# A change to a kernel

A Trainium2 kernel in Tile. Each change is traced through the code before it is run; then its result is given, and at the end why.

## The inputs

From the reference program:

~~~python
D_MODEL = 2048
BATCH = 1
SEQ = 256
DEPTH = 2
N_MIXERS = 4
HEADS_PER_GROUP = 4
GROUP_WIDTH = D_MODEL // N_MIXERS
HEAD_DIM = GROUP_WIDTH // HEADS_PER_GROUP
MIX_WIDTH = N_MIXERS * GROUP_WIDTH
ROPE_THETA = 10000.0
Q_BLOCK = 128
RET_CHUNK = 128
HGRN_CHUNK = 64
NSA_CMP_LEN = 32
NSA_CMP_STRIDE = 16
NSA_SLC_LEN = 64
NSA_TOPK = 16
NSA_WINDOW = 512
N_MEM = 256
XATTN_HEADS = 4
XATTN_DIM = 128
D_FF = 5632
CONV_WIDTH = 3
NORM_EPS = 1e-6
MASK_VALUE = -1e30
FORCED_SCORE = 1e4
MIN_FORGET = 1e-6
IN_COLS = 12 * GROUP_WIDTH + 6 * HEAD_DIM + 3 * HEADS_PER_GROUP
kernel_name = 'hybrid_parallel_head_groups_decoder'
_drawn_inputs = setup_inputs
def setup_inputs(seed: int = 0) -> dict:
    key = jax.random.key(seed)
    k = jax.random.split(key, 26)
    f32 = jnp.float32
    def normal(kk, shape, scale):
        return jax.random.normal(kk, shape, f32) * scale
    def gain(kk, shape):
        return 1.0 + 0.02 * jax.random.normal(kk, shape, f32)
    L = DEPTH
    XW = XATTN_HEADS * XATTN_DIM
    offset = jax.random.randint(k[2], (BATCH, 1), 0, 1024, dtype=jnp.int32)
    return {
        'x': normal(k[0], (BATCH, SEQ, D_MODEL), 1.0),
        'mem': normal(k[1], (BATCH, N_MEM, D_MODEL), 1.0),
        'positions': offset + jnp.arange(SEQ, dtype=jnp.int32)[None, :],
        'mix_norm': gain(k[3], (L, D_MODEL)),
        'w_in': normal(k[4], (L, D_MODEL, IN_COLS), D_MODEL ** -0.5),
        'ret_norm': gain(k[5], (L, GROUP_WIDTH)),
        'hgrn_lb_logits': normal(k[6], (L, GROUP_WIDTH), 0.5),
        'hgrn_norm': gain(k[7], (L, GROUP_WIDTH)),
        'nsa_pos_k': normal(k[8], (L, NSA_CMP_LEN, HEAD_DIM), 0.1),
        'nsa_pos_v': normal(k[9], (L, NSA_CMP_LEN, HEAD_DIM), 0.1),
        'nsa_w_ck': normal(k[10], (L, NSA_CMP_LEN, HEAD_DIM, HEAD_DIM), (NSA_CMP_LEN * HEAD_DIM) ** -0.5),
        'nsa_w_cv': normal(k[11], (L, NSA_CMP_LEN, HEAD_DIM, HEAD_DIM), (NSA_CMP_LEN * HEAD_DIM) ** -0.5),
        'w_out': normal(k[12], (L, MIX_WIDTH, D_MODEL), MIX_WIDTH ** -0.5),
        'xattn_norm': gain(k[13], (L, D_MODEL)),
        'mem_norm': gain(k[14], (L, D_MODEL)),
        'xattn_wq': normal(k[15], (L, D_MODEL, XW), D_MODEL ** -0.5),
        'xattn_wk': normal(k[16], (L, D_MODEL, XW), D_MODEL ** -0.5),
        'xattn_wv': normal(k[17], (L, D_MODEL, XW), D_MODEL ** -0.5),
        'xattn_wo': normal(k[18], (L, XW, D_MODEL), XW ** -0.5),
        'ffn_norm': gain(k[19], (L, D_MODEL)),
        'ffn_w_up': normal(k[20], (L, D_MODEL, 2 * D_FF), D_MODEL ** -0.5),
        'ffn_conv_w': normal(k[21], (L, CONV_WIDTH, 2 * D_FF), CONV_WIDTH ** -0.5),
        'ffn_conv_b': normal(k[22], (L, 2 * D_FF), 0.01),
        'ffn_w_down': normal(k[23], (L, D_FF, D_MODEL), D_FF ** -0.5),
        'final_norm': gain(k[24], (D_MODEL,)),
    }
def setup_inputs(seed=0):
    import zlib
    import numpy as np
    out = dict(_drawn_inputs(seed))
    spreads = {}
    factors = {'ret_norm': 6.309,
     'hgrn_norm': 6.772,
     'nsa_pos_k': 8.0,
     'xattn_norm': 8.0,
     'mem_norm': 8.0,
     'ffn_norm': 2.743,
     'ffn_conv_b': 5.695,
     'final_norm': 2.84}
    for name, (base, spread) in spreads.items():
        noise = np.random.default_rng([zlib.crc32(name.encode()), seed]).standard_normal(out[name].shape)
        drawn = base * np.exp(spread * noise) if base else spread * noise
        out[name] = jnp.asarray(drawn.astype(out[name].dtype))
    for name, factor in factors.items():
        out[name] = (out[name] * factor).astype(out[name].dtype)
    return out
~~~

## The kernel

This version passes the check below. Parts that the changes do not touch are left out, as marked.

~~~python
import math
from contextlib import ExitStack
import numpy as np
import concourse.bass as bass
import concourse.tile as tile
from concourse import mybir
F32 = mybir.dt.float32
F32R = mybir.dt.float32r
I32 = mybir.dt.int32
U8 = mybir.dt.uint8
AF = mybir.ActivationFunctionType
OP = mybir.AluOpType
AX = mybir.AxisListType
L = 2
S = 256
D = 2048
H = 4
KT = D // 128
FF = 5632
FT = FF // 128
EPS = 1e-6
SCALE = 128 ** -0.5
NEG = -1e30
ROUND = 1.5 * 2.0 ** 23
SEG = {}
# ... lines 26 to 31 left out
IN_GROUPS = (("gq", "B", ("gq",)), ("gf", "A", ("gf",)), ("gi", "A", ("gi",)),
# ... lines 33 to 36 left out
ROUNDS = (8, 8, 8, 6, 6, 8)
CHUNK = [(c * 512, c * 512 + 512) for c in range(4)]
def plan():
    units = []
    def add(name, l, ks, segs):
        units.append((name, l, tuple(ks), tuple(segs)))
    def add_b(name, l, o, first):
        for p, j in PAIR if first else APART:
            add(name, l, range(4 * j, 4 * j + 4), [(o + 256 * p, o + 256 * p + 256)])
    def add_up(l, g, j):
        add("ffn_w_up", l, range(4 * j, 4 * j + 4), [(o + g * 128, o + g * 128 + 128) for o in (0, FF)])
    for l in range(L):
        for _, kind, segs in IN_GROUPS:
# ... lines 50 to 81 left out
def ffn_order():
    order, g0 = [], 0
    down = []
    for n in ROUNDS:
        order += [("up", g, None) for g in (g0, g0 + 1)] if g0 else [("first", 0, None)]
        order += down
        order += [("up", g, None) for g in range(g0 + 2, g0 + n)]
        gs = list(range(g0 // 2, (g0 + n) // 2))
        down = [("down", gs, c) for c in range(4)]
        g0 += n
    order += [("down0", gs[:-1], 0), ("down0", gs[:-1], 1), ("down1", gs[-1:], 0), ("down1", gs[-1:], 1)]
    return order + down[2:]
APART = tuple((p, j) for p in range(2) for j in range(4))
PAIR = ((0, 0), (1, 0), (0, 1), (1, 1), (0, 2), (0, 3), (1, 2), (1, 3))
WO_ORDER = ((0, 0), (1, 0), (0, 1), (1, 1), (2, 0), (2, 1), (3, 0), (3, 1))
OUT_PAIRS = (4, 5, 6, 7, 2, 3, 0, 1)
def pairs(js):
    return [(2 * j, 2 * j + 1) for j in js]
def width(u):
    return len(u[2]) * sum(b - a for a, b in u[3])
PC = {}
_o = 0
for _n, _w in (("mix", 16), ("xattn", 16), ("mem", 16), ("ffn", 16), ("ret", 4), ("hgrn", 4),
               ("cw", 3 * 2 * FT), ("cb", 2 * FT), ("pk", 32), ("pv", 32)):
    PC[_n] = _o
    _o += _w
NPC = _o
def shape_consts():
    f = np.float32
    i = np.arange(128)
    c = {}
    lg = np.log1p(-np.exp2(-5.0 - np.arange(H)))
    rel = (i[None, :] - i[:, None]).astype(np.float64)
    dec = np.zeros((128, H, 2, 128))
    for h in range(H):
        dec[:, h, 0] = np.where(rel >= 0, np.exp(lg[h] * np.maximum(rel, 0)), 0.0)
        dec[:, h, 1] = np.exp(lg[h] * (rel + 128))
    ident = np.eye(128)
    ones = np.ones((128, 128))
    tri = (i[:, None] >= i[None, :]) * 1.0
    T = np.zeros((128, 8, 128))
    M = np.zeros((128, 5, 128), np.float32)
    for n in range(128):
# ... lines 125 to 129 left out
        M[n // 8 * 8:n, 0, n] = 1
        for e, b in enumerate((8, 16, 32, 64)):
            mid = n // (2 * b) * 2 * b + b
            for j in ((1 + e,) if b < 64 else (4, 6)):
# ... lines 134 to 136 left out
                    T[n + 1:mid, j, n] = 1
            if n >= mid:
                M[mid - b:mid, 1 + e, n] = 1
        T[n + 1:, 5, n] = 1
        T[:n + 1, 7, n] = 1
    sbm = np.where(i[:, None] < i[None, :], 0.0, NEG)
    cm = np.concatenate([np.zeros((128, 128)), np.where(i[None, :] > i[:, None], NEG, 0.0)], axis=1)
    last = np.arange(15) * 16 + 31
    ok = np.stack([last[None, :] <= (t * 128 + i)[:, None] for t in range(2)], axis=1)
    inv = (10000.0 ** (-(np.arange(64) / 64))).astype(f)
    half_pi = np.full((128, 1), np.pi / 2)
    parts = [("ident", ident), ("ones", ones), ("inv", np.broadcast_to(inv, (128, 64))), ("hpi", half_pi),
             ("tri", tri), ("dec", dec * SCALE), ("sbm", sbm), ("cm", cm),
             ("sel", (i[:, None] % 32 == np.arange(15)[None, :]) * 1.0), ("cadd", np.where(ok, 0.0, NEG)), ("cmul", ok * 1.0)]
    off, cols = {}, 0
    for n, a in parts:
        w = a.reshape(128, -1).shape[1]
        off[n] = (cols, w)
        cols += w
    big = np.concatenate([a.reshape(128, -1).astype(f) for _, a in parts], axis=1)
    return off, np.ascontiguousarray(big), np.concatenate([T, M], axis=1).astype(f)
TWO_PI = 2 * np.pi
def _center(v):
    r = math.fmod(v, TWO_PI)
    return r - TWO_PI if r > math.pi else r
def _split9(v):
    a = round(v * 512) / 512
    return a, v - a
C1 = _split9(_center(2.0 ** 22))
C0 = _split9(_center(2.0 ** 12))
TP = _split9(TWO_PI)
class Unit:
    __slots__ = ("off", "cols", "nk", "pe", "end", "ks", "raw", "hi", "lo", "at")
def body(ctx, tc, w, x, xt_in, mem, mem_t, pos, consts, masks, pars, lbl, wck, wcv, fnorm, out):
    nc = tc.nc
    AHEAD, HI, LO = 6, 3, 2
    off, _, _ = shape_consts()
    units_w = iter(plan())
    cursor = [0]
    sb = ctx.enter_context(tc.tile_pool(name="sb", bufs=1))
    pp = ctx.enter_context(tc.tile_pool(name="pp", bufs=4, space=bass.MemoryType.PSUM))
    ctx.enter_context(tc.manual_schedule())
    V, A, P, T = nc.vector, nc.scalar, nc.gpsimd, nc.tensor
    count = [0]
    def nm(p):
        count[0] += 1
        return f"{p}{count[0]}"
    def s_tile(shape):
        return sb.tile(shape, F32, name=nm("s"), tag="s", bufs=NS)
    def small(n):
        return sb.tile([128, n], F32, name=nm("m"), tag="m", bufs=32, padded_shape=[128, 16])
    def wk(shape):
        return pp.tile(shape, F32, name=nm("wk"), tag="wk", bufs=4)
    def acc(shape):
        return pp.tile(shape, F32, name=nm("acc"), tag="acc", bufs=4)
    def xt_tile(tag):
        return sb.tile([128, 2, 256], F32R, name=nm(tag), tag=tag, bufs=16)
    def f(ap):
        return ap.bitcast(F32)
    table = [None]
    TABLES = {AF.Exp: "natural_log_exp_and_others", AF.Ln: "natural_log_exp_and_others", AF.Silu: "silu_and_others",
              AF.Sin: "silu_and_others", AF.Sigmoid: "sigmoid_and_others"}
    def load_table(func):
        want = TABLES.get(func, table[0])
        if want != table[0]:
            A.preload_act_table_set(want)
            table[0] = want
    def act(o, i, func, scale=1.0, bias=0.0, accum=None):
        load_table(func)
        if accum is None:
            A.activation(o, i, func, bias=bias, scale=scale)
        else:
            A.activation(o, i, func, bias=bias, scale=scale, accum_out=accum)
    def tt(o, a, b, op):
        V.tensor_tensor(o, a, b, op=op)
    def stt(o, a, s, b, op0, op1):
        V.scalar_tensor_tensor(o, a, s, b, op0=op0, op1=op1)
    def ts(o, a, s1, s2, op0, op1=None):
        if op1 is None:
            V.tensor_scalar(o, a, s1, None, op0=op0)
        else:
            V.tensor_scalar(o, a, s1, s2, op0=op0, op1=op1)
    def hi_part(dst, ps, g=None):
        if g is None:
            A.copy(dst[:, 0, :], ps)
        else:
            act(dst[:, 0, :], ps, AF.Copy, scale=g)
    def lo_part(dst, ps, g=None):
        if g is None:
            tt(dst[:, 1, :], ps, f(dst[:, 0, :]), OP.subtract)
        else:
            stt(dst[:, 1, :], ps, g, f(dst[:, 0, :]), OP.mult, OP.subtract)
    held = [0]
    def bank(shape):
        while held[0] >= 4:
            yield
        held[0] += 1
        return wk(shape)
    def drop():
        held[0] -= 1
    def bc(ap, n):
        return ap[:, None, :].to_broadcast([128, n, ap.shape[-1]])
    ncst = sum(v[1] for v in off.values())
    cst = sb.tile([128, ncst], F32, name="cst", tag="cst")
    msk = sb.tile([128, 5, 128], U8, name="msk", tag="msk")
    seg = sb.tile([128, 1024], F32R, name="seg", tag="seg")
    cmps = sb.tile([128, 2, 128], F32, name="cmps", tag="cmps")
    P.memset(cmps, 0.0)
    def c(n, a=0, b=None):
        o, wd = off[n]
        return cst[:, o + a:o + (wd if b is None else b)]
    ident = c("ident")
    xs = [[sb.tile([128, 512], F32, name=f"x{t}{k}", tag=f"x{t}{k}") for k in range(4)] for t in range(2)]
    par = [sb.tile([128, NPC], F32, name=f"par{l}", tag="par", bufs=2) for l in range(L)]
    posi = sb.tile([128, 2], I32, name="posi", tag="posi")
    early = off["tri"][0]
    nc.sync.dma_start(par[0][:, 0:16], pars[0, :, 0:16])
    def turned(src, k, q):
        r = []
        for p in range(2):
            o = s_tile([128, 2, 256])
            q.dma_start(o, src[2 * k + p].rearrange("p (a b) -> p a b", a=2))
            r.append(o)
        return r
    def more(i):
        if i in (1, 3, 5, 7):
            k = i // 2
            for t in range(2):
                nc.sync.dma_start(xs[t][k], x[t * 128:(t + 1) * 128, k * 512:(k + 1) * 512])
        elif i == 6:
            nc.sync.dma_start(cst[:, 0:early], consts[:, 0:early])
            nc.sync.dma_start(posi, pos.rearrange("b (t p) -> p (b t)", p=128))
        elif i in (14, 16, 18, 20):
            g = (i - 14) // 2
            n = 4 if g < 3 else 1
            stage[g] = s_tile([128, n, 128])
            nc.sync.dma_start(stage[g], masks[:, 4 * g:4 * g + n])
        elif i in (19, 21, 23, 25):
            g = (i - 19) // 2
            j = stage.pop(g)
            if g < 2:
                A.copy(seg[:, 512 * g:512 * g + 512], j.rearrange("p a b -> p (a b)"))
            else:
                n = j.shape[1]
                P.tensor_copy(msk[:, 4 * g - 8:4 * g - 8 + n], j)
        elif i == 26:
            nc.sync.dma_start(par[0][:, 16:], pars[0, :, 16:])
        elif i == 32:
            nc.sync.dma_start(cst[:, early:], consts[:, early:])
        elif i == 100:
            nc.sync.dma_start(par[1], pars[1])
    stage = {}
    def pc(l, n, i):
        o = PC[n] + i
        return par[l][:, o:o + 1]
    tabs = sb.tile([128, 2, 2, 64], F32, name="tabs", tag="tabs")
    rtab = sb.tile([128, 2, 2, 64], F32, name="rtab", tag="rtab")
    front, lanes = [], [[], [], []]
    def start(gen):
        front.append(gen)
    def advance(gen):
        try:
            next(gen)
            return True
        except StopIteration:
            return False
    def staggered(gens, gap):
        live, n = [], 0
        gens = list(gens)
        while live or gens:
            if gens and n % gap == 0:
                live.append(gens.pop(0))
            live[:] = [g for g in live if advance(g)]
            n += 1
            yield
    def tick():
        front[:] = [g for g in front if advance(g)]
        for lane in lanes:
            if lane and not advance(lane[0]):
                lane.pop(0)
    units = []
    def unit(pe, end, ks):
        u = Unit()
        spec = next(units_w)
        u.off, u.nk = cursor[0], len(spec[2])
        u.cols = sum(b - a for a, b in spec[3])
        u.pe, u.end, u.ks = pe, end, ks
        u.raw = u.hi = u.lo = None
        cursor[0] += 128 * u.nk * u.cols
        units.append(u)
    def u_dma(u):
        n = u.nk * u.cols
        u.raw = sb.tile([128, n], F32, name=nm("raw"), tag="raw", bufs=AHEAD - LO + 1, padded_shape=[128, 1024])
        nc.sync.dma_start(u.raw, bass.AP(tensor=w.tensor, offset=u.off, ap=[[n, 128], [1, n]]))
    def u_hi(u):
        n = u.nk * u.cols
        u.hi = sb.tile([128, n], F32R, name=nm("hi"), tag="hi", bufs=HI + 1, padded_shape=[128, 1024])
        A.copy(u.hi, u.raw)
    def u_lo(u):
        n = u.nk * u.cols
        u.lo = sb.tile([128, n], F32R, name=nm("lo"), tag="lo", bufs=LO + 1, padded_shape=[128, 1024])
        tt(u.lo, u.raw, f(u.hi), OP.subtract)
        u.raw = None
    def mm_a(u, ps, xk, kk, n, first, last, rows=(0, 1)):
        hi = u.hi[:, kk * n:(kk + 1) * n]
        lo = u.lo[:, kk * n:(kk + 1) * n]
        for t in rows:
            xh = xk[:, 0, t * 128:(t + 1) * 128]
            xl = xk[:, 1, t * 128:(t + 1) * 128]
            T.matmul(ps[t][:, 0:n], lhsT=xh, rhs=hi, start=first, stop=False)
            T.matmul(ps[t][:, 0:n], lhsT=xh, rhs=lo, start=False, stop=False)
            T.matmul(ps[t][:, 0:n], lhsT=xl, rhs=hi, start=False, stop=last)
    def group_a(src, klists, n, end, st=None, first=True, last=True):
        st = {} if st is None else st
        z = len(klists) - 1
        for i, kl in enumerate(klists):
            def pe(u, i=i, kl=kl):
                if first and i == 0:
                    st["ps"] = [acc([128, 512]) for _ in range(2)]
                for j, k in enumerate(kl):
                    mm_a(u, st["ps"], src(k), j, n, first and i == 0 and j == 0,
                         last and i == z and j == len(kl) - 1)
            def done():
                start(end(st.pop("ps")))
            unit(pe, done if last and i == z else None, lambda kl=kl: tuple(src(k) for k in kl))
        return st
    def group_tail(src, klists, n, ends):
        st = {}
        z = len(klists) - 1
        late = []
        def products(u, kl, i, rows):
            for j, k in enumerate(kl):
                mm_a(u, st["ps"], src(k), j, n, i == 0 and j == 0, i == z and j == len(kl) - 1, rows)
        for i, kl in enumerate(klists):
            def pe(u, i=i, kl=kl):
                if i == 0:
                    st["ps"] = [acc([128, 512]) for _ in range(2)]
                if i < z - LO:
                    products(u, kl, i, (0, 1))
                elif i == z - LO:
                    late.extend((units[u.at + d], klists[i + d], i + d) for d in range(LO + 1))
                    late[:] = [(v, v.hi, v.lo, a, b) for v, a, b in late]
                    for v, _, _, a, b in late:
                        products(v, a, b, (0,))
                else:
                    for v, hi, lo, a, b in late:
                        v.hi, v.lo = hi, lo
                        products(v, a, b, (1,))
                    del late[:]
            def done(i=i):
                start(ends[i == z](st["ps"][i == z]))
            unit(pe, done if i in (z - LO, z) else None,
                 lambda i=i: tuple(src(k) for kl in (klists if i >= z - LO else klists[:i + 1]) for k in kl))
            units[-1].at = len(units) - 1
    def group_b(src, ends, order):
        sts = [{} for _ in ends]
        for g, i in order:
            def pe(u, i=i, st=sts[g]):
                if i == 0:
                    st["ps"] = [acc([128, 2, 256]) for _ in range(2)]
                for kk in range(4):
                    xk = src(4 * i + kk)
                    a, z = i == 0 and kk == 0, i == 3 and kk == 3
                    for q in range(2):
                        o = st["ps"][q]
                        at = kk * 256 + q * 128
                        T.matmul(o.rearrange("p a b -> p (a b)"), lhsT=u.hi[:, at:at + 128],
                                 rhs=xk.rearrange("p a b -> p (a b)"), start=a, stop=False)
                        T.matmul(o[:, 1, :], lhsT=u.lo[:, at:at + 128], rhs=xk[:, 0, :], start=False, stop=z)
            def done(st=sts[g], end=ends[g]):
                start(end(st.pop("ps")))
            unit(pe, done if i == 3 else None, lambda i=i: tuple(src(4 * i + kk) for kk in range(4)))
    def whole(ps):
        o = s_tile([128, 2, 256])
        for q in range(2):
            A.copy(o[:, q, :], ps[q][:, 1, :])
        yield
        for q in range(2):
            tt(o[:, q, :], ps[q][:, 0, :], o[:, q, :], OP.add)
        return o
    def rsqrt(ms, n, scale):
        m, y, z = small(n), small(n), small(n)
        ts(m, ms, scale, EPS, OP.mult, OP.add)
        yield
        act(y, m, AF.Ln)
        act(y, y, AF.Exp, scale=-0.5)
        yield
        tt(z, y, y, OP.mult)
        tt(z, z, m, OP.mult)
        ts(z, z, -0.5, 1.5, OP.mult, OP.add)
        tt(y, y, z, OP.mult)
        return y
    class Norm:
        def __init__(self, src, l, name, tag):
            self.src, self.l, self.name, self.tag = src, l, name, tag
            self.k = [None] * KT
            self.ss = None
            self.r = self.rb = None
        def squares(self, k, rows=(0, 1)):
            if self.ss is None:
                self.ss = sb.tile([128, 2, 4], F32, name=nm("ss"), tag="ss", bufs=2)
            for t in rows:
                act(s_tile([128, 512]), self.src(t, k), AF.Square, accum=self.ss[:, t, k:k + 1])
        def chunk(self, k):
            ps = []
            for p in range(2):
                o = yield from bank([128, 2, 256])
                for q in range(2):
                    for t in range(2):
                        T.transpose(o[:, q, t * 128:(t + 1) * 128],
                                    self.src(t, k)[:, (2 * p + q) * 128:(2 * p + q + 1) * 128], ident)
                    ps.append((o[:, q, :], 4 * k + 2 * p + q, xt_tile(self.tag)))
            yield
            for o, i, x_ in ps:
                hi_part(x_, o, pc(self.l, self.name, i))
            yield
            for o, i, x_ in ps:
                lo_part(x_, o, pc(self.l, self.name, i))
                self.k[i] = x_
            drop()
            drop()
        def chunk_of(self, k, tiles):
            ps = [(tiles[i // 2][:, i % 2, :], 4 * k + i, xt_tile(self.tag)) for i in range(4)]
            for o, i, x_ in ps:
                hi_part(x_, o, pc(self.l, self.name, i))
            yield
            for o, i, x_ in ps:
                lo_part(x_, o, pc(self.l, self.name, i))
                self.k[i] = x_
        def finish(self, rows=True, keep=None):
            tot = small(2)
            V.tensor_reduce(tot, self.ss, axis=AX.X, op=OP.add)
            y = yield from rsqrt(tot, 2, 1.0 / D)
            tag = keep or "r"
            r = sb.tile([128, 2], F32, name=nm("r"), tag=tag, bufs=1 if keep else 2)
            V.tensor_copy(r, y)
            if rows:
                dg = s_tile([128, 2, 128])
                for t in range(2):
                    ts(dg[:, t, :], ident, r[:, t:t + 1], None, OP.mult)
                yield
                ps = yield from bank([128, 256])
                T.matmul(ps, lhsT=c("ones"), rhs=dg.rearrange("p a b -> p (a b)"), start=True, stop=True)
                yield
                self.rb = sb.tile([128, 256], F32, name=nm("rb"), tag=tag + "b", bufs=1 if keep else 2)
                A.copy(self.rb, ps)
                drop()
            self.r = r
    def known(norm):
        while norm.r is None:
            yield
    def tables():
        pf = small(2)
        V.tensor_copy(pf, posi)
        n64 = lambda: s_tile([128, 2, 64])
        def rnd(o, a, s):
            ts(o, a, s, ROUND, OP.mult, OP.add)
            ts(o, o, -ROUND, None, OP.add)
        ang, n, lo = n64(), n64(), n64()
# ... lines 496 to 503 left out
        hi = n
# ... lines 505 to 529 left out
    def rope(ps, dst, t, nh):
        p = ps.rearrange("p (h x) -> p h x", h=nh)
        d = dst.rearrange("p (h x) -> p h x", h=nh)
        cs = bc(rtab[:, t, 0, :], nh)
        sn = bc(rtab[:, t, 1, :], nh)
        j = s_tile([128, nh, 128])
        tt(d[:, :, 0:64], p[:, :, 0:64], cs, OP.mult)
        tt(d[:, :, 64:128], p[:, :, 64:128], cs, OP.mult)
        tt(j[:, :, 0:64], p[:, :, 64:128], sn, OP.mult)
        tt(j[:, :, 64:128], p[:, :, 0:64], sn, OP.mult)
        tt(d[:, :, 0:64], d[:, :, 0:64], j[:, :, 0:64], OP.subtract)
        tt(d[:, :, 64:128], d[:, :, 64:128], j[:, :, 64:128], OP.add)
    def layer(l):
        W = {}
        nrm = W["nrm"] = NORM[l]
        src = lambda k: nrm.k[k]
        mix = [None] * 16
        W["mix"] = mix
        def need(*names):
            while any(n not in W for n in names):
                yield
        def rt(t):
            return nrm.r[:, t:t + 1]
        def ev_rb(name, scale=None):
            def ev(ps):
                o = yield from whole(ps)
                yield from known(nrm)
                if scale is None:
                    tt(o, o, bc(nrm.rb, 2), OP.mult)
                else:
                    stt(o, o, scale, bc(nrm.rb, 2), OP.mult, OP.mult)
                part = W.pop(name + "0", None)
                if part is None:
                    W[name + "0"] = o
                else:
                    W[name] = [part, o]
            return ev
        def ev_act(name, func):
            def ev(ps):
                yield from known(nrm)
                r = []
                for t in range(2):
                    o = s_tile([128, 512])
                    act(o, ps[t], func, scale=rt(t))
                    r.append(o)
                W[name] = r
            return ev
        def ev_gates(ps):
            yield from ()
            r = []
            for t in range(2):
                o = s_tile([128, 512])
                act(o, ps[t], AF.Silu, scale=rt(t))
                r.append(o)
            W["rg"], W["gg"] = r, W.pop("gx")
            for t in range(2):
                act(W["gg"][t], W["gg"][t], AF.Silu)
        def ev_rope(name):
            def ev(ps):
                yield from known(nrm)
                r = []
                for t in range(2):
                    o = s_tile([128, 512])
                    rope(ps[t], o, t, 4)
                    r.append(o)
                    yield
                W[name] = r
            return ev
# ... lines 598 to 617 left out
        def ev_k2(ps):
            yield from known(nrm)
            nv = s_tile([128, 2, 2, 128])
            for t in range(2):
                act(nv[:, t, 0, :], ps[t][:, 0:128], AF.Copy, scale=rt(t))
                act(nv[:, t, 1, :], ps[t][:, 256:384], AF.Copy, scale=rt(t))
                rope(ps[t][:, 128:256], W["nk"][t][:, 384:512], t, 1)
                yield
            W["nv"] = nv
        def to_feat(src_t, heads):
            ps = yield from bank([128, len(heads), 256])
            for q, h in enumerate(heads):
                for t in range(2):
                    T.transpose(ps[:, q, t * 128:(t + 1) * 128], src_t[t][:, h * 128:(h + 1) * 128], ident)
            yield
            o = s_tile([128, len(heads), 256])
            A.copy(o, ps)
            drop()
            return o
        def to_mix(y, heads, base, gname):
# ... lines 638 to 649 left out
            drop()
        def cols(h):
            return slice(h * 128, (h + 1) * 128)
        def hgrn():
# ... lines 654 to 698 left out
            for t in range(2):
                parts = [sb.tile([128, 512], F32R, name=nm("lg"), tag="s", bufs=NS) for _ in range(2)]
# ... lines 701 to 715 left out
            for p in range(2):
# ... lines 717 to 719 left out
                de = sb.tile([128, 4, 4, 128], F32, name=nm("de"), tag="de", bufs=1)
                db = sb.tile([128, 2, 4, 128], F32, name=nm("db"), tag="db", bufs=1)
# ... lines 722 to 869 left out
        def nsa():
# ... lines 871 to 883 left out
            def wload(i, g):
                t_ = s_tile([128, 4, 128])
                P.dma_start(t_, (wck, wcv)[i][l, 4 * g:4 * g + 4].rearrange("l d e -> d l e"))
                ws[i, g] = t_
# ... lines 888 to 901 left out
            kc = sb.tile([128, 15], F32, name=nm("kc"), tag="kc", bufs=1)
            vc = sb.tile([128, 128], F32, name=nm("vc"), tag="vc", bufs=1)
# ... lines 904 to 1024 left out
        def ret():
# ... lines 1026 to 1037 left out
            def score(h):
                qh, kh = qT[h // 2][:, h % 2, :], kT[h // 2][:, h % 2, :]
                ps = yield from bank([128, 384])
                T.matmul(ps[:, 0:256], lhsT=kh[:, 0:128], rhs=qh, start=True, stop=True)
                T.matmul(ps[:, 256:384], lhsT=kh[:, 128:256], rhs=qh[:, 128:256], start=True, stop=True)
                yield
                o = s_tile([128, 384])
                tt(o[:, 0:256], ps[:, 0:256], c("dec", 256 * h, 256 * h + 256), OP.mult)
                tt(o[:, 256:384], ps[:, 256:384], c("dec", 256 * h, 256 * h + 128), OP.mult)
                drop()
                st.append(o)
# ... lines 1049 to 1052 left out
            def out_pair(p):
# ... lines 1054 to 1060 left out
                stat = sb.tile([128, 4, 6], F32, name=nm("bs"), tag="bs", bufs=2)
                mv = sb.tile([128, 4, 2], F32, name=nm("mv"), tag="mv", bufs=2)
# ... lines 1063 to 1081 left out
        def sticks():
            yield from staggered([stick(h) for h in range(H)], 3)
        def begin():
            lanes[0].append(hgrn())
            lanes[1].append(nsa())
            lanes[2].append(sticks())
            lanes[2].append(ret())
# ... lines 1089 to 1101 left out
        def pe_first(u):
            begin()
            pe0(u)
        units[at0].pe = pe_first
        nx = Norm(lambda t, k: xs[t][k], l, "xattn", "xt")
        def add_chunk(k, norm, rows, after=None):
            def ev(ps):
                for t in range(2):
                    tt(xs[t][k], xs[t][k], ps[t], OP.add)
                yield
                start(norm.chunk(k))
                norm.squares(k)
                if k == 3:
                    yield
                    yield from norm.finish(rows)
                    if after:
                        after()
# ... lines 1119 to 1125 left out
        X = {}
        mtiles, mtok = {}, {}
        nm_ = Norm(lambda t, k: mtok[t, k], l, "mem", "mg")
        def memory():
            for k in range(2):
                mtiles[k] = turned(mem_t, k, P)
            yield
            for k in range(4):
                yield from nm_.chunk_of(k, mtiles.pop(k))
                if k < 2:
                    mtiles[k + 2] = turned(mem_t, k + 2, P)
# ... lines 1137 to 1151 left out
        def mem_known():
            while "r" not in MEM:
                yield
        X["q"], X["k"] = [], []
        def ev_xq(ps):
            o = yield from whole(ps)
            X["q"].append(o)
        def ev_xk(ps):
            o = yield from whole(ps)
            yield from mem_known()
            tt(o, o, bc(MEM["rb"], 2), OP.mult)
            X["k"].append(o)
            if len(X["k"]) == 2:
                yield
                X["p"] = {}
                rs = small(2)
                ts(rs, nx.r, SCALE, None, OP.mult)
                lanes[0].append(staggered([xsoft(h, rs) for h in range(H)], 1))
        X["v"] = {}
        def ev_xv(v):
            def ev(ps):
                yield from mem_known()
                o = s_tile([128, 2, 256])
                for t in range(2):
                    act(o[:, t, :], ps[t][:, 0:256], AF.Copy, scale=MEM["r"][:, t:t + 1])
                X["v"][v] = o
                for q in range(2):
                    start(xout(2 * v + q))
            return ev
# ... lines 1181 to 1211 left out
        def xout(h):
# ... lines 1213 to 1222 left out
            yield
            lo_part(o, po)
            drop()
            xo[h] = o
        at1 = len(units)
        group_b(lambda k: nx.k[k], [ev_xq] * 2, PAIR)
        group_b(lambda k: nm_.k[k], [ev_xk] * 2, APART)
# ... lines 1230 to 1232 left out
        if l == 0:
            hook(at1 - 14, lambda: start(mem_factor()))
        nf = Norm(lambda t, k: xs[t][k], l, "ffn", "xt")
        xsrc = lambda q: xo[q]
        wo = {}
        for k, j in WO_ORDER:
            wo[k] = group_a(xsrc, pairs([j]), 512, add_chunk(k, nf, True), st=wo.get(k), first=j == 0, last=j == 1)
        gts = {}
        def ev_up(g):
            def ev(ps):
                u = yield from whole(ps)
                yield from known(nf)
                tt(u, u, bc(nf.rb, 2), OP.mult)
                yield
                o = s_tile([128, 2, 256])
                for q in range(2):
                    ft = q * FT + g
                    act(o[:, q, :], u[:, q, :], AF.Identity, scale=pc(l, "cw", 4 * FT + ft), bias=pc(l, "cb", ft))
                yield
                for q in range(2):
                    ft = q * FT + g
                    stt(o[:, q, 1:256], u[:, q, 0:255], pc(l, "cw", 2 * FT + ft), o[:, q, 1:256], OP.mult, OP.add)
                    stt(o[:, q, 2:256], u[:, q, 0:254], pc(l, "cw", ft), o[:, q, 2:256], OP.mult, OP.add)
                yield
                act(o[:, 0, :], o[:, 0, :], AF.Silu)
                yield
                tt(o[:, 0, :], o[:, 0, :], o[:, 1, :], OP.mult)
                yield
                x_ = xt_tile("mg")
                hi_part(x_, o[:, 0, :])
                yield
                lo_part(x_, o[:, 0, :])
                gts[g] = x_
            return ev
        def ev_part(k):
            def ev(ps):
                yield from ()
                for t in range(2):
                    tt(xs[t][k], xs[t][k], ps[t], OP.add)
            return ev
        nn = None
        if l + 1 < L:
            nn = NORM[l + 1] = Norm(lambda t, k: xs[t][k], l + 1, "mix", "xt")
        def ev_last(k):
            return last_chunk(k) if nn is None else add_chunk(k, nn, True, lambda: scale_tables(nn))
        gsrc = lambda q: gts.get(q)
        tail = [FT // 2 - 1]
        part = {}
        for what, g, k in ffn_order():
            if what == "first":
                group_b(lambda q: nf.k[q], [ev_up(0), ev_up(1)], PAIR)
            elif what == "up":
                group_b(lambda q: nf.k[q], [ev_up(g)], APART[:4])
            elif what == "down" and g[-1] == tail[-1] and k == 3 and nn is None:
                group_tail(gsrc, pairs(g), 512, (last_rows(0), last_rows(1)))
            elif what == "down":
                group_a(gsrc, pairs(g), 512, ev_last(k) if g[-1] == tail[-1] else ev_part(k))
            elif what == "down0":
                part[k] = group_a(gsrc, pairs(g), 512, None, last=False)
            else:
                group_a(gsrc, pairs(g), 512, ev_last(k), st=part[k], first=False)
    fin = {}
    def last_chunk(k):
        def ev(ps):
            if k == 2:
                load_table(AF.Exp)
            if k == 0:
                fin["g"] = []
                for j in range(4):
                    g = s_tile([128, 512])
                    P.dma_start(g, bass.AP(tensor=fnorm.tensor, offset=j * 512, ap=[[0, 128], [1, 512]]))
                    fin["g"].append(g)
                fin["n"] = Norm(lambda t, q: xs[t][q], 0, None, None)
            n = fin["n"]
            for t in range(2):
                tt(xs[t][k], xs[t][k], ps[t], OP.add)
            yield
            n.squares(k)
            for t in range(2):
                tt(xs[t][k], xs[t][k], fin["g"][k], OP.mult)
        return ev
    def last_rows(t):
        def ev(ps):
            n = fin["n"]
            tt(xs[t][3], xs[t][3], ps, OP.add)
            n.squares(3, (t,))
            tot = small(1)
            V.tensor_reduce(tot, n.ss[:, t], axis=AX.X, op=OP.add)
            steps = rsqrt(tot, 1, 1.0 / D)
            while True:
                try:
                    next(steps)
                except StopIteration as e:
                    r = e.value
                    break
            for q in range(4):
                if q % 2 == 0:
                    act(xs[t][q], xs[t][q], AF.Copy, scale=r[:, 0:1])
                elif q == 1:
                    ts(xs[t][q], xs[t][q], r[:, 0:1], None, OP.mult)
                else:
                    stt(xs[t][q], xs[t][q], r[:, 0:1], fin["g"][q], OP.mult, OP.mult)
                nc.sync.dma_start(out[t * 128:(t + 1) * 128, q * 512:(q + 1) * 512], xs[t][q])
            yield from ()
        return ev
    def scale_tables(norm):
        for t in range(2):
            ts(rtab[:, t], tabs[:, t], norm.r[:, t:t + 1], None, OP.mult)
    hooks = {}
    def hook(i, fn):
        hooks.setdefault(i, []).append(fn)
    NORM, MEM, xT = {}, {}, {}
    def first_norm():
        n = NORM[0]
        for k in range(4):
            yield from n.chunk_of(k, xT.pop(k))
        for k in range(4):
            yield
            n.squares(k)
            yield
        yield from n.finish(True)
        yield from tables()
        scale_tables(n)
    NORM[0] = Norm(lambda t, k: xs[t][k], 0, "mix", "xt")
    for l in range(L):
        layer(l)
    n = len(units)
    for i in range(AHEAD):
        if i < 4:
            xT[i] = turned(xt_in, i, nc.sync)
        u_dma(units[i])
    load_table(AF.Exp)
    first = first_norm()
    next(first)
    u_hi(units[0])
    u_hi(units[1])
    next(first)
    start(first)
    u_hi(units[2])
    for i in range(LO):
        u_lo(units[i])
    for i in range(n):
        if i + AHEAD < n:
            u_dma(units[i + AHEAD])
        more(i)
        if i + HI < n:
            u_hi(units[i + HI])
        if i + LO < n:
            u_lo(units[i + LO])
        u = units[i]
        for _ in range(100):
            if None not in u.ks():
                break
            tick()
        u.pe(u)
        u.hi = u.lo = None
        tick()
        if u.end:
            u.end()
        for fn in hooks.get(i, ()):
            fn()
    for _ in range(400):
        if not front and not any(lanes):
            break
        tick()
NS = 20
def kernel(**inputs):
    import concourse.bacc as bacc
    from concourse.bass_utils import run_bass_kernel_spmd
    nc, arrays, _ = build(inputs)
    r = run_bass_kernel_spmd(nc, [arrays], core_ids=[0])
    return r.results[0]["out_0_dram"]
def host_arrays(inputs):
    inp = {k: np.asarray(v) for k, v in inputs.items()}
    units = plan()
    total = sum(128 * width(u) for u in units)
    w = np.empty(total, np.float32)
    o = 0
    for name, l, ks, segs in units:
        src = inp[name][l]
        n = sum(b - a for a, b in segs)
        size = 128 * len(ks) * n
        dst = w[o:o + size].reshape(128, len(ks), n)
        for i, k in enumerate(ks):
            at = 0
            for a, b in segs:
                dst[:, i, at:at + b - a] = src[k * 128:(k + 1) * 128, a:b]
                at += b - a
        o += size
    def cols(a):
        return a.reshape(L, -1, 128).transpose(0, 2, 1)
    pars = np.concatenate(
        [cols(inp["mix_norm"]), cols(inp["xattn_norm"]), cols(inp["mem_norm"]), cols(inp["ffn_norm"]),
         cols(inp["ret_norm"]), cols(inp["hgrn_norm"]), cols(inp["ffn_conv_w"]), cols(inp["ffn_conv_b"]),
         cols(inp["nsa_pos_k"]), cols(inp["nsa_pos_v"])], axis=2)
    _, big, masks = shape_consts()
    def turned(a):
        return a.T.reshape(8, 2, 128, S).transpose(0, 2, 1, 3).reshape(8, 128, 2 * S)
    return {"w": w, "x": inp["x"][0], "xt": turned(inp["x"][0]), "mem": inp["mem"][0], "memt": turned(inp["mem"][0]), "positions": inp["positions"], "consts": big,
            "masks": masks, "pars": pars, "hgrn_lb_logits": inp["hgrn_lb_logits"], "nsa_w_ck": inp["nsa_w_ck"],
            "nsa_w_cv": inp["nsa_w_cv"], "final_norm": inp["final_norm"]}
def build(inputs, bodyfn=body):
    import concourse.bacc as bacc
    nc = bacc.Bacc("TRN2", target_bir_lowering=False, num_devices=1)
    arrays, args = {}, []
    for name, a in host_arrays(inputs).items():
        a = np.ascontiguousarray(a)
        arrays[f"in_{name}_dram"] = a
        args.append(nc.dram_tensor(f"in_{name}_dram", a.shape, mybir.dt.from_np(a.dtype), kind="ExternalInput").ap())
    out = nc.dram_tensor("out_0_dram", (1, S, D), mybir.dt.from_np(np.dtype("float32")), kind="ExternalOutput").ap()
    with tile.TileContext(nc) as tc, ExitStack() as ctx:
        bodyfn(ctx, tc, *args, out.rearrange("b s d -> (b s) d"))
    return nc, arrays, out
~~~

## The check

Each version is built for the chip and then run in the instruction-level simulator with its race detector on. The run must end, and the outputs must be finite and agree with the reference within bounds. A version can fail by a data race, a semaphore race, a deadlock, NaN or inf, wrong values, a read of memory that it has not written, or a refusal by the build. The simulator fills memory that was never written with NaN and refuses most reads of bytes that still belong to an earlier tile. Tile gives a tile its slot at its first write; tiles of one tag take their slots in the order in which the code first writes them, while other ready work may be reordered; a deadlock over slots is found when the kernel is built.

## Change 1, to the kernel above

~~~diff
--- before.py
+++ after.py
@@ -146,6 +146,7 @@
     inv = (10000.0 ** (-(np.arange(64) / 64))).astype(f)
     half_pi = np.full((128, 1), np.pi / 2)
     parts = [("ident", ident), ("ones", ones), ("inv", np.broadcast_to(inv, (128, 64))), ("hpi", half_pi),
+             ("eps", np.full((128, 1), EPS)),
              ("tri", tri), ("dec", dec * SCALE), ("sbm", sbm), ("cm", cm),
              ("sel", (i[:, None] % 32 == np.arange(15)[None, :]) * 1.0), ("cadd", np.where(ok, 0.0, NEG)), ("cmul", ok * 1.0)]
     off, cols = {}, 0
@@ -250,7 +251,7 @@
     par = [sb.tile([128, NPC], F32, name=f"par{l}", tag="par", bufs=2) for l in range(L)]
     posi = sb.tile([128, 2], I32, name="posi", tag="posi")
     early = off["tri"][0]
-    nc.sync.dma_start(par[0][:, 0:16], pars[0, :, 0:16])
+    nc.scalar.dma_start(par[0][:, 0:16], pars[0, :, 0:16])
     def turned(src, k, q):
         r = []
         for p in range(2):
@@ -324,18 +325,24 @@
         u.raw = u.hi = u.lo = None
         cursor[0] += 128 * u.nk * u.cols
         units.append(u)
+    def parts_of(u):
+        n = u.nk * u.cols
+        return ((0, n // 2), (n // 2, n)) if u.off == 0 else ((0, n),)
     def u_dma(u):
         n = u.nk * u.cols
         u.raw = sb.tile([128, n], F32, name=nm("raw"), tag="raw", bufs=AHEAD - LO + 1, padded_shape=[128, 1024])
-        nc.sync.dma_start(u.raw, bass.AP(tensor=w.tensor, offset=u.off, ap=[[n, 128], [1, n]]))
+        for a, b in parts_of(u):
+            nc.sync.dma_start(u.raw[:, a:b], bass.AP(tensor=w.tensor, offset=u.off + a, ap=[[n, 128], [1, b - a]]))
     def u_hi(u):
         n = u.nk * u.cols
         u.hi = sb.tile([128, n], F32R, name=nm("hi"), tag="hi", bufs=HI + 1, padded_shape=[128, 1024])
-        A.copy(u.hi, u.raw)
+        for a, b in parts_of(u):
+            A.copy(u.hi[:, a:b], u.raw[:, a:b])
     def u_lo(u):
         n = u.nk * u.cols
         u.lo = sb.tile([128, n], F32R, name=nm("lo"), tag="lo", bufs=LO + 1, padded_shape=[128, 1024])
-        tt(u.lo, u.raw, f(u.hi), OP.subtract)
+        for a, b in parts_of(u):
+            tt(u.lo[:, a:b], u.raw[:, a:b], f(u.hi[:, a:b]), OP.subtract)
         u.raw = None
     def mm_a(u, ps, xk, kk, n, first, last, rows=(0, 1)):
         hi = u.hi[:, kk * n:(kk + 1) * n]
@@ -360,32 +367,39 @@
                 start(end(st.pop("ps")))
             unit(pe, done if last and i == z else None, lambda kl=kl: tuple(src(k) for k in kl))
         return st
-    def group_tail(src, klists, n, ends):
+    def group_tail(src, klists, n, end, half):
         st = {}
         z = len(klists) - 1
         late = []
-        def products(u, kl, i, rows):
+        w = n // 2
+        def products(hi, lo, kl, i, p):
             for j, k in enumerate(kl):
-                mm_a(u, st["ps"], src(k), j, n, i == 0 and j == 0, i == z and j == len(kl) - 1, rows)
+                xk = src(k)
+                a, b = i == 0 and j == 0, i == z and j == len(kl) - 1
+                t, c0, c1 = ((0, 0, n), (1, 0, w), (1, w, n))[p]
+                xh, xl = (xk[:, q, t * 128:(t + 1) * 128] for q in range(2))
+                o = st["ps"][p][:, 0:c1 - c0]
+                T.matmul(o, lhsT=xh, rhs=hi[:, j * n + c0:j * n + c1], start=a, stop=False)
+                T.matmul(o, lhsT=xh, rhs=lo[:, j * n + c0:j * n + c1], start=False, stop=False)
+                T.matmul(o, lhsT=xl, rhs=hi[:, j * n + c0:j * n + c1], start=False, stop=b)
         for i, kl in enumerate(klists):
             def pe(u, i=i, kl=kl):
                 if i == 0:
-                    st["ps"] = [acc([128, 512]) for _ in range(2)]
+                    st["ps"] = [acc([128, 512]), acc([128, 512]), wk([128, 512])]
                 if i < z - LO:
-                    products(u, kl, i, (0, 1))
+                    for p in range(3):
+                        products(u.hi, u.lo, kl, i, p)
                 elif i == z - LO:
-                    late.extend((units[u.at + d], klists[i + d], i + d) for d in range(LO + 1))
-                    late[:] = [(v, v.hi, v.lo, a, b) for v, a, b in late]
-                    for v, _, _, a, b in late:
-                        products(v, a, b, (0,))
-                else:
-                    for v, hi, lo, a, b in late:
-                        v.hi, v.lo = hi, lo
-                        products(v, a, b, (1,))
+                    late.extend((units[u.at + d].hi, units[u.at + d].lo, klists[i + d], i + d) for d in range(LO + 1))
+                    for p in range(2):
+                        for v in late:
+                            products(*v, p)
+                        end(0, None, st["ps"][0]) if p == 0 else half(st["ps"][1])
+                    for v in late:
+                        products(*v, 2)
+                    end(1, half, st["ps"][2])
                     del late[:]
-            def done(i=i):
-                start(ends[i == z](st["ps"][i == z]))
-            unit(pe, done if i in (z - LO, z) else None,
+            unit(pe, None,
                  lambda i=i: tuple(src(k) for kl in (klists if i >= z - LO else klists[:i + 1]) for k in kl))
             units[-1].at = len(units) - 1
     def group_b(src, ends, order):
@@ -414,17 +428,20 @@
         for q in range(2):
             tt(o[:, q, :], ps[q][:, 0, :], o[:, q, :], OP.add)
         return o
-    def rsqrt(ms, n, scale):
+    def rsqrt(ms, n, scale, more=None):
         m, y, z = small(n), small(n), small(n)
-        ts(m, ms, scale, EPS, OP.mult, OP.add)
+        more = c("eps") if more is None else more
+        act(y, ms, AF.Ln, scale=scale, bias=more)
+        ts(m, ms, scale, more, OP.mult, OP.add)
+        act(y, y, AF.Exp, scale=-0.5)
+        ts(m, m, -0.5, None, OP.mult)
         yield
-        act(y, m, AF.Ln)
-        act(y, y, AF.Exp, scale=-0.5)
-        yield
-        tt(z, y, y, OP.mult)
-        tt(z, z, m, OP.mult)
-        ts(z, z, -0.5, 1.5, OP.mult, OP.add)
-        tt(y, y, z, OP.mult)
+        if n == 1:
+            stt(z, y, m, y, OP.mult, OP.mult)
+        else:
+            tt(z, y, y, OP.mult)
+            tt(z, z, m, OP.mult)
+        stt(y, z, 1.5, y, OP.add, OP.mult)
         return y
     class Norm:
         def __init__(self, src, l, name, tag):
@@ -1284,7 +1301,7 @@
             elif what == "up":
                 group_b(lambda q: nf.k[q], [ev_up(g)], APART[:4])
             elif what == "down" and g[-1] == tail[-1] and k == 3 and nn is None:
-                group_tail(gsrc, pairs(g), 512, (last_rows(0), last_rows(1)))
+                group_tail(gsrc, pairs(g), 512, last_rows, last_half)
             elif what == "down":
                 group_a(gsrc, pairs(g), 512, ev_last(k) if g[-1] == tail[-1] else ev_part(k))
             elif what == "down0":
@@ -1306,35 +1323,45 @@
             n = fin["n"]
             for t in range(2):
                 tt(xs[t][k], xs[t][k], ps[t], OP.add)
-            yield
+            if k < 2:
+                yield
             n.squares(k)
             for t in range(2):
                 tt(xs[t][k], xs[t][k], fin["g"][k], OP.mult)
         return ev
-    def last_rows(t):
-        def ev(ps):
-            n = fin["n"]
-            tt(xs[t][3], xs[t][3], ps, OP.add)
-            n.squares(3, (t,))
-            tot = small(1)
-            V.tensor_reduce(tot, n.ss[:, t], axis=AX.X, op=OP.add)
-            steps = rsqrt(tot, 1, 1.0 / D)
-            while True:
-                try:
-                    next(steps)
-                except StopIteration as e:
-                    r = e.value
-                    break
-            for q in range(4):
-                if q % 2 == 0:
-                    act(xs[t][q], xs[t][q], AF.Copy, scale=r[:, 0:1])
-                elif q == 1:
-                    ts(xs[t][q], xs[t][q], r[:, 0:1], None, OP.mult)
-                else:
-                    stt(xs[t][q], xs[t][q], r[:, 0:1], fin["g"][q], OP.mult, OP.mult)
-                nc.sync.dma_start(out[t * 128:(t + 1) * 128, q * 512:(q + 1) * 512], xs[t][q])
-            yield from ()
-        return ev
+    def last_half(ps):
+        x1, n = xs[1][3], fin["n"]
+        tt(x1[:, 0:256], x1[:, 0:256], ps[:, 0:256], OP.add)
+        act(s_tile([128, 256]), x1[:, 0:256], AF.Square, accum=n.ss[:, 1, 3:4])
+        so_far(1, 4)
+        tt(x1[:, 0:256], x1[:, 0:256], fin["g"][3][:, 0:256], OP.mult)
+    def so_far(t, k):
+        fin[t] = small(1)
+        V.tensor_reduce(fin[t], fin["n"].ss[:, t, 0:k], axis=AX.X, op=OP.add)
+        ts(fin[t], fin[t], 1.0 / D, EPS, OP.mult, OP.add)
+    def last_rows(t, half, ps):
+        at = 0 if half is None else 256
+        x3 = xs[t][3]
+        if half is None:
+            so_far(t, 3)
+        tt(x3[:, at:512], x3[:, at:512], ps[:, 0:512 - at], OP.add)
+        tot = small(1)
+        act(s_tile([128, 512 - at]), x3[:, at:512], AF.Square, accum=tot)
+        tt(x3[:, at:512], x3[:, at:512], fin["g"][3][:, at:512], OP.mult)
+        steps = rsqrt(tot, 1, 1.0 / D, fin[t])
+        while True:
+            try:
+                next(steps)
+            except StopIteration as e:
+                r = e.value
+                break
+        for q in (1, 0, 2, 3):
+            if q == 0:
+                act(xs[t][q], xs[t][q], AF.Copy, scale=r[:, 0:1])
+            else:
+                ts(xs[t][q], xs[t][q], r[:, 0:1], None, OP.mult)
+            (nc.scalar if q in (0, 3) else nc.sync).dma_start(out[t * 128:(t + 1) * 128, q * 512:(q + 1) * 512],
+                                                               xs[t][q])
     def scale_tables(norm):
         for t in range(2):
             ts(rtab[:, t], tabs[:, t], norm.r[:, t:t + 1], None, OP.mult)
@@ -1344,7 +1371,7 @@
     NORM, MEM, xT = {}, {}, {}
     def first_norm():
         n = NORM[0]
-        for k in range(4):
+        for k in range(1, 4):
             yield from n.chunk_of(k, xT.pop(k))
         for k in range(4):
             yield
@@ -1357,20 +1384,34 @@
     for l in range(L):
         layer(l)
     n = len(units)
-    for i in range(AHEAD):
-        if i < 4:
-            xT[i] = turned(xt_in, i, nc.sync)
-        u_dma(units[i])
+    xT[0] = turned(xt_in, 0, nc.scalar)
+    u_dma(units[0])
+    u_dma(units[1])
+    for i in range(1, 4):
+        xT[i] = turned(xt_in, i, nc.sync)
+        u_dma(units[i + 1])
+    u_dma(units[5])
     load_table(AF.Exp)
     first = first_norm()
-    next(first)
-    u_hi(units[0])
+    first_parts = parts_of(units[0])
+    u = units[0]
+    u.hi = sb.tile([128, 1024], F32R, name=nm("hi"), tag="hi", bufs=HI + 1)
+    u.lo = sb.tile([128, 1024], F32R, name=nm("lo"), tag="lo", bufs=LO + 1)
+    tiles = xT.pop(0)
+    for h, (a, b) in enumerate(first_parts):
+        xk = [xt_tile("xt") for _ in range(2)]
+        for i in range(2):
+            hi_part(xk[i], tiles[h][:, i, :], pc(0, "mix", 2 * h + i))
+        for i in range(2):
+            lo_part(xk[i], tiles[h][:, i, :], pc(0, "mix", 2 * h + i))
+            NORM[0].k[2 * h + i] = xk[i]
+        A.copy(u.hi[:, a:b], u.raw[:, a:b])
+        tt(u.lo[:, a:b], u.raw[:, a:b], f(u.hi[:, a:b]), OP.subtract)
+    u.raw = None
     u_hi(units[1])
-    next(first)
+    u_lo(units[1])
     start(first)
     u_hi(units[2])
-    for i in range(LO):
-        u_lo(units[i])
     for i in range(n):
         if i + AHEAD < n:
             u_dma(units[i + AHEAD])
~~~

### Trace

1. The hunks in order.
 - `shape_consts` gains a one-column part "eps" before "tri".
 - `par[0][:, 0:16]` is loaded from the scalar queue.
 - `parts_of` cuts unit 0 in two for `u_dma`, `u_hi`, `u_lo` (tags raw, hi, lo).
 - `group_tail` uses two acc banks and one wk bank, and calls `end` and `half` inside `pe`.
 - `rsqrt` takes `more`, reads `c("eps")`, and has one yield fewer.
 - The `group_tail` call passes `last_rows, last_half`.
 - `last_chunk` yields only for k < 2.
 - `last_half`, `so_far` and a new `last_rows` write `fin[0]`, `fin[1]`, `ss` and `xs`.
 - `first_norm` starts at chunk 1.
 - The prologue writes chunk 0 and unit 0 inline.

2. The constants. The widths were 128+128+64+1+128+1024+128+256+15+30+30 = 1932 columns, 7728 bytes. They are now 1933, or 7732 bytes, and both round to 7744 at 32 bytes. `off`, `big` and `ncst` come from the same list, so every offset shifts together. "eps" sits at column 321 and `early` is 322, so the DMA at `i == 6` carries it.

3. Is eps read before that DMA is issued? `start(first)` now happens with no step taken. The tick at i=0 does hi of chunk 1. i=1 does lo of chunk 1 and hi of chunk 2, i=2 lo of chunk 2 and hi of chunk 3, and i=3 lo of chunk 3. `squares(0)` falls at i=4, `squares(1)` at 6, `squares(2)` at 8 and `squares(3)` at 10. `finish` starts at i=11, past 6. The `xs` loads at i = 1, 3, 5, 7 also precede their squares.

4. Do the first units find their tiles? By `PAIR`, units 0 and 1 need k 0..3, which the inline code sets. Units 2 and 3 need 4..7, set by the tick at i=1. Units 4 to 7 need 8..15, set by i=2 and i=3. No entry is None.

5. `ev_gates` does not wait for `nrm.r`. Could it now come too late? The first norm runs one tick later than before, and `rsqrt` gives one tick back, so `r` appears at the same tick. Other norms have it one tick earlier.

6. Unit 0. n = 4 × 256 = 1024 and `off` is 0, so the parts are (0,512) and (512,1024). The DRAM pattern `offset=u.off + a`, `[[n, 128], [1, b - a]]` reads columns a to b of each row. Only unit 0 has offset 0. Inline, `hi[:, a:b]` and `lo[:, a:b]` are written for both halves before unit 0's matmuls. `tiles[h][:, i, :]` with parameter 2h+i equals the former `tiles[i // 2][:, i % 2, :]` for k=0.

7. Slots in the prologue. raw has AHEAD-LO+1 = 5 slots and six units are loaded, so unit 5's DMA waits for raw 0. Raw 0 is released by the inline copies and subtracts. Those need `par[0]` and xT[0] from the scalar queue and unit 0's DMAs, which lead the sync queue. Nothing they need stands behind unit 5's DMA, so there is no cycle. hi first writes go 0, 1, 2 in 4 slots; lo go 0, 1 in 3; s holds 8 of 20.

8. Names. The body-level loop rebinds `u`, `h`, `a`, `b`, `xk`, `tiles`, `i`; `n` stays `len(units)`. `w = n // 2` is local to `group_tail`, and `u_dma` still sees the tensor. `more` inside `rsqrt` shadows the function only there.

9. `rsqrt` arithmetic. v = ms·scale + more. y = exp(-0.5 ln v), m = -0.5 v. For n=1, z = y·m·y; otherwise z = y·y·m. Both are -0.5 v y², and (z+1.5)·y is the former Newton step. Is the bias operand legal? ACTIVATE takes bias as an immediate or a [128,1] pointer, and the Vector engine takes a [P,1] scalar. The Trainium skill's VectorE page warns that a same-engine [P,1] scalar is stale without a semaphore. Here m feeds `stt` right after `ts(m, m, -0.5, ...)`, and these are tile accesses, for which Tile emits the wait. Ln and Exp share one table set. Hidden callers in `out_pair` and others pass an `ms` not printed.

10. Tail units. The last round gives pairs 18..21, so there are four klists, z=3, z-LO=1. The group is the last of `ffn_order()`. Its units are n-4..n-1. Unit n-3 gathers units n-3, n-2, n-1; `u_lo(units[i + LO])` has just made n-1's lo, and its hi was made one unit earlier. Units n-2 and n-1 match neither branch and issue nothing, having been consumed already.

11. Products. p=0 is rows 0, columns 0..512; p=1 rows 1, columns 0..256; p=2 rows 1, columns 256..512. Each has its own 2 KiB bank. `start=a` is true once per bank, in the hi product of i=0, j=0. One `first_mm` per bank clears nothing foreign, and `stop=b` comes in the last product. All eight k are covered: i=0 in unit n-4, i=1..3 in n-3.

12. The wk bank is taken without raising `held`. Could four banks be held then? The users of `bank` are norm chunks, attention lanes and the like. In the last layer's final units only `last_chunk(2)` is in `front`, and it uses acc banks. The earlier wk tiles have their readers already written, so a slot frees. The two acc tiles take the slots of chunk 1's group, whose adds were issued during chunk 2's units.

13. Is `last_chunk(2)` complete before `last_rows(0)`? Its end is started after unit n-5. The tick after unit n-4's `pe` runs it to the end, since k=2 has no yield: add, squares, multiply by g. Then unit n-3 calls `last_rows(0, ...)`. With the old yield the squares would have come after; the hunk removes exactly that yield. `fin["n"]` and `fin["g"]` were set by chunk 0's first tick.

14. Sums. Row 0: `so_far(0, 3)` reads ss columns 0..2, all written, and gives sum/D+EPS; `tot` holds chunk 3. Row 1: `last_half` writes `ss[:, 1, 3:4]` from columns 0..256, then `so_far(1, 4)` reads four written columns. `last_rows(1, half, ps)` has at=256, adds `ps[:, 0:256]` into columns 256..512 and squares those. EPS enters once in each row. Column 3 of row 0 is never written and never read.

15. Gains and output. Chunks 0..2 are multiplied by g in `last_chunk`, chunk 3 in `last_half` and `last_rows` after its Square. The Vector write after the Scalar read of `x3` is a tracked tile dependence. The old q=3 multiply by g is gone from the scaling, so g applies once. The q loop (1, 0, 2, 3) stores all four chunks for both t. The Scalar-queue stores wait on the Scalar copy for q=0 and on the Vector result for q=3, and neither needs a later Scalar instruction.

16. Weighing. The riskiest new access is `ss[:, 0, 0:3]` with `xs[0][2]` in unit n-3, closed by `if k < 2: yield`. Next is eps at i=11 against its DMA at i=6. Unseen callers of `rsqrt` leave a little doubt. The forecast is that the version passes.

Verdict before the run: it passes the check (chance of passing: 88 in 100).

### Result

The version passed the check. It also gave the right result on a Trainium2 chip.

## Why change 1 passed

A near version read memory that it had not written, or went out of bounds:

~~~text
RuntimeError: Attempt to read data for sbuf tensor ss4258_23432 (id: 3647) accessed memory that's potentially conflicting with
  - ss2903_15616 (line 454, 
~~~

From that version to this one:

~~~diff
--- before.py
+++ after.py
@@ -1324,5 +1324,6 @@
             for t in range(2):
                 tt(xs[t][k], xs[t][k], ps[t], OP.add)
-            yield
+            if k < 2:
+                yield
             n.squares(k)
             for t in range(2):
~~~

The most fragile place is the first call of `last_rows`, which now runs inside the matmul closure instead of as a started generator. `last_chunk(2)` is started after unit n-5, so its first advance is the tick after unit n-4's `pe`. Unit n-3's `pe` then calls `last_rows(0, ...)` before any further tick. `so_far(0, 3)` reduces `ss[:, 0, 0:3]`, so column 2 must already be written. `if k < 2:` before `yield` lets chunk 2 do its add and `n.squares(k)` in that single tick.

With the plain `yield`, `squares(2)` comes one tick later, after the reduce. The tag `ss` has `bufs=2`, so the unwritten column still holds an older tile's bytes. The message says a read of `ss4258` conflicts with `ss2903`. It does not name the column or the reader; `so_far(0, 3)` is the likely one, since the guard is the only line that differs.

In the earlier kernel the same `yield` was harmless. There `last_rows(0)` was started only after the tick of unit n-3, and that tick had run the squares.

The deciding rule is that a read must come after the write in code order. The order comes from the code, and the refusal from the check and the message. The passing version also gave the right result on the chip.

The trace in hindsight. The forecast was right. Step 13 decided it: it placed `last_chunk(2)` in the tick after unit n-4, ahead of unit n-3's call, and said that with the old yield "the squares would have come after", which the near version's run bears out. Step 4 took the order of the first group from `PAIR`, while the lines that build that group and fill its plan are left out. Step 9 could not see every caller of `rsqrt`; the pass settles that doubt for the check's inputs, and likewise the uncounted wk bank of step 12.

To carry over. When an epilogue moves out of a started generator into the code that issues the matmuls, count the ticks its producers still need, and check that every accumulator column it reduces is written before the call.
